# A change to a kernel

A Trainium2 kernel in raw Bass. Each change is traced through the code before it is run; then its result is given, and at the end why.

## The inputs

From the reference program:

~~~python
D_MODEL = 2048
BATCH = 1
SEQ = 256
DEPTH = 1
HEAD_DIM = 128
ROPE_THETA = 10000.0
Q_BLOCK = 128
LN_EPS = 1e-5
DEEPNORM_ALPHA = (2 * DEPTH) ** 0.25
DEEPNORM_BETA = (8 * DEPTH) ** -0.25
FFN_HIDDEN = 256 * ((8 * D_MODEL // 3 + 255) // 256)
NSA_HEADS = 8
NSA_KV_GROUPS = 2
NSA_HPG = NSA_HEADS // NSA_KV_GROUPS
CMP_BLOCK = 32
CMP_STRIDE = 16
CMP_HIDDEN = 2 * HEAD_DIM
SEL_BLOCK = 64
SEL_TOPK = 16
WIN = 512
DIL_PATTERNS = ((128, 1), (512, 4), (2048, 16))
N_DIL = len(DIL_PATTERNS)
DIL_HPG = 4
DIL_HEADS = N_DIL * DIL_HPG
NSA_Q_W = NSA_HEADS * HEAD_DIM
NSA_KV_W = NSA_KV_GROUPS * HEAD_DIM
NSA_GATE_W = NSA_HEADS * 3
DIL_W = DIL_HEADS * HEAD_DIM
IN_SIZES = (NSA_Q_W, NSA_KV_W, NSA_KV_W, NSA_KV_W, NSA_KV_W, NSA_KV_W, NSA_KV_W, NSA_GATE_W,
            DIL_W, DIL_W, DIL_W, D_MODEL, D_MODEL)
IN_WIDTH = sum(IN_SIZES)
BRANCH_A_W = NSA_HEADS * HEAD_DIM
BRANCH_B_W = DIL_HPG * HEAD_DIM
kernel_name = "hybrid_nsa_dilated_macaron_deepnorm"
~~~

The reference program's inputs, by name, type and shape:

~~~text
x: float32 [1, 256, 2048]
ffn1_w_gate: float32 [1, 2048, 5632]
ffn1_w_up: float32 [1, 2048, 5632]
ffn1_w_down: float32 [1, 5632, 2048]
ln_ffn1_g: float32 [1, 2048]
ln_ffn1_b: float32 [1, 2048]
w_in: float32 [1, 2048, 11288]
cmp_k_pos: float32 [1, 32, 128]
cmp_k_w1: float32 [1, 4096, 256]
cmp_k_w2: float32 [1, 256, 128]
cmp_v_pos: float32 [1, 32, 128]
cmp_v_w1: float32 [1, 4096, 256]
cmp_v_w2: float32 [1, 256, 128]
w_branch_a: float32 [1, 1024, 2048]
w_branch_b: float32 [1, 512, 2048]
w_o: float32 [1, 2048, 2048]
ln_mix_g: float32 [1, 2048]
ln_mix_b: float32 [1, 2048]
ffn2_w_gate: float32 [1, 2048, 5632]
ffn2_w_up: float32 [1, 2048, 5632]
ffn2_w_down: float32 [1, 5632, 2048]
ln_ffn2_g: float32 [1, 2048]
ln_ffn2_b: float32 [1, 2048]
~~~

## The kernel

This version passes the check below. Parts that the changes do not touch are left out, as marked.

~~~python
import itertools
from contextlib import ExitStack
import numpy as np
import concourse.bass as bass
from concourse import mybir
F32 = mybir.dt.float32
F32R = mybir.dt.float32r
ALU = mybir.AluOpType
ACT = mybir.ActivationFunctionType
AX_X = mybir.AxisListType.X
P = 128
D = 2048
TOKENS = 256
TILES = TOKENS // P
HEAD = 128
HIDDEN = 5632
COLS = 512
KT = D // P
FT = HIDDEN // P
RING = 4
SLOT_KT = 2
SLOT = SLOT_KT * COLS
LAG = 2
BANKS = 4
OUT_PIECES = ((0, 1024), (1024, 1536), (1536, D))
# ... lines 26 to 42 left out
GROUPS = 2
HPG = 4
NSA_HEADS = GROUPS * HPG
CMP_BLOCK, CMP_STRIDE = 32, 16
N_CMP = (TOKENS - CMP_BLOCK) // CMP_STRIDE + 1
CMP_HIDDEN = 2 * HEAD
CMP_SLOTS = CMP_BLOCK // SLOT_KT
N_BLK = GROUPS * N_CMP
WIDE = 66
V_ROW = 64
KV_ROWS = V_ROW + 2 * N_BLK
PATTERNS = ((128, 1), (512, 4), (2048, 16))
NSA_GATES = NSA_HEADS * 3
# ... lines 56 to 69 left out
CHUNK_END = {_o: _n for _n, (_o, _s) in enumerate(MIX_SEQ) if _s == (CMP_SLOTS if _o == "cmp" else 8) - 1}
ENDED = {_n: _o for _o, _n in CHUNK_END.items() if _o in range(len(MIX_ORDER))}
CMP_END = CHUNK_END["cmp"]
CMP_BANK = BANKS - 1
SLC, WINDOW, CMP, DIL = range(4)
Z_PIECES = ((0, 512), (512, 1024), (1024, 2048))
PIECES = 2 * SPLIT + KT // SLOT_KT - SPLIT
UNITS = [(SLC, 0, 40), (WINDOW, 0, 0), (SLC, 1, 0), (WINDOW, 1, 0), (CMP, 0, 0), (CMP, 1, 0),
# ... lines 78 to 86 left out
        self.k, self.uses, self.t, self.at, self.by_pos = 1, [1, 1, 0, 0], {}, {}, {}
# ... lines 88 to 90 left out
        self.k, self.bank, self.use = k, bank_, use
def plan():
    pl = Plan()
    def task(name, bank=None):
        b = pl.k % BANKS if bank is None else bank
        pl.t[name] = Task(pl.k, b, pl.uses[b])
# ... lines 97 to 108 left out
    def place(name, earliest):
        pos = earliest
        while pos in busy:
            pos += 1
        busy.add(pos)
        pl.at[name] = pos
        return pos
    place(("kcT",), 10)
    place(("vcT",), 11)
    place(("gates",), 24)
    place(("gatesT",), 30)
    place(("hidT",), CMP_END + 4)
    place(("kvcmp",), CMP_END + 11)
    scored = probs_read = pv_read = 0
    for u, (kind, g, ready) in enumerate(UNITS):
        first = max(ready, scored + 1)
        last = first
        if kind != WINDOW:
            for tile in range(TILES):
                last = place(("qT", u, tile), max(first, last))
        if kind == DIL or (kind == SLC and g == 0):
            for tile in range(TILES):
                last = place(("kT", u, tile), last)
        n_scores = 1 if kind == CMP else n_blocks(u)
        if kind == CMP:
            last = max(last, pl.at[("kvcmp",)])
        earliest = max(last + 5 if kind != WINDOW else scored + 1, probs_read - 1)
        for j in range(n_scores):
            earliest = place(("s", u, j), earliest)
# ... lines 138 to 161 left out
    for name, pos in pl.at.items():
# ... lines 163 to 190 left out
def build(nc, x, xT_c, vec_c, w1_gate, w1_up, w1_down, ln1_g, ln1_b, w_in, ck_w2, cv_w2, ckv_w1,
# ... lines 192 to 196 left out
    pl = plan()
    T = pl.t
    ctx = ExitStack()
    with ctx:
        def sb(name, shape, dt=F32, stack=ctx):
            return stack.enter_context(nc.sbuf_tensor(name, shape, dt))
        def sem(name):
            return ctx.enter_context(nc.semaphore(name))
        small = sb("small", [P, TILES * N_CMP + TILES + P])
# ... lines 206 to 210 left out
        at = 1152 + 4 * (160 + 128 + 128 + 48 + 16 + 8)
# ... lines 212 to 214 left out
        w_hi = sb("w_hi", [P, RING, SLOT], F32R)
        w_lo = sb("w_lo", [P, RING, SLOT], F32R)
        act_hi = sb("act_hi", [P, KT, TOKENS], F32R)
        act_lo = sb("act_lo", [P, KT, TOKENS], F32R)
        resid = sb("resid", [P, TILES, D])
        ln_nat = sb("ln_nat", [P, 2, D])
        over = ExitStack()
        cmp_sum = sb("cmp_sum", [KV_ROWS, CMP_HIDDEN], F32, over)
# ... lines 223 to 230 stand in the diff
        affine = sb("affine", [P, 2, 2, TOKENS])
        over = ExitStack()
        hT_hi = sb("hT_hi", [P, FT, TOKENS], F32R, over)
        hT_lo = sb("hT_lo", [P, FT, TOKENS], F32R, over)
        gate_t = sb("gate_t", [P, TILES, COLS], F32, over)
        hid = sb("hid", [P, TILES, COLS], F32, over)
        over.close()
        chunks_lo = sb("chunks_lo", [P, 8, TILES, COLS])
        over = ExitStack()
        oT_hi = sb("oT_hi", [P, 12, TOKENS], F32R, over)
        oT_lo = sb("oT_lo", [P, 12, TOKENS], F32R, over)
        over.close()
        over = ExitStack()
# ... lines 244 to 249 stand in the diff
        rot_k = sb("rot_k", [P, TILES, COLS])
        rot_tmp = sb("rot_tmp", [P, TILES, COLS])
        qT = sb("qT", [P, HPG, TOKENS])
        kT = sb("kT", [P, HPG, TOKENS])
        over = ExitStack()
        wg_both = sb("wg_both", [P, (KT - 1) * 2 * NSA_GATES + WIDE], F32R, over)
        over.close()
        s0 = sb("s0", [P, HPG, P])
        s1 = sb("s1", [P, HPG, TOKENS])
        pT = sb("pT", [P, 3, HPG, P])
        o_a = sb("o_a", [P, TILES, NSA_HEADS * HEAD])
        rope = sb("rope", [P, 2, TILES, HEAD])
        masks = sb("masks", [P, 3, TOKENS])
        wg_raw = o_a[:, 0, 0:KT * NSA_GATES]
        gate_sum = o_a[0:2 * NSA_GATES, 1, 0:TOKENS]
        fold_cmp = vec_rows[0:KV_ROWS, 0:2 * N_BLK]
        fold_gates = vec_rows[0:2 * NSA_GATES, 2 * N_BLK:2 * N_BLK + NSA_GATES]
# ... lines 267 to 270 left out
        blk_hi = [blk_both[:, :, V_ROW * v:V_ROW * v + N_BLK] for v in range(2)]
        blk_lo = [blk_both[:, :, V_ROW * v + N_BLK:V_ROW * v + 2 * N_BLK] for v in range(2)]
        negmax = sb("negmax", [P, len(UNITS) + 1, 8])
        sums = sb("sums", [P, len(UNITS) + 1, 8])
        dilw = sb("dilw", [P, 6, 3, 8])
        x_raw = chunks_lo[:, 0:4].rearrange("p a t (k n) -> p (a t k) n", n=TOKENS)
# ... lines 277 to 283 stand in the diff
        o_add = ln_nat[:, 1, 1024:1536].rearrange("p (h n) -> p h n", h=HPG)
        cw2 = ln_nat[:, 1, 1536:2048].rearrange("p (v k n) -> p v k n", v=2, k=2)
        cmp_mask = small[:, 0:TILES * N_CMP].rearrange("p (t n) -> p t n", t=TILES)
        any_seen = small[:, TILES * N_CMP:TILES * N_CMP + TILES]
        ident = small[:, TILES * N_CMP + TILES:]
        posT = vecT[:, 4 * KT:].rearrange("p (v j) -> p v j", v=2)
        by_token = [nc.dram_tensor(f"by_token{v}", [TOKENS, COLS], F32, kind="Internal").ap() for v in range(3)]
# ... lines 291 to 294 left out
        bank = ctx.enter_context(nc.psum_tensor("bank", [P, BANKS, 512], F32))
# ... lines 296 to 299 left out
        acc_emptied = [sem("acc_emptied0"), sem("acc_emptied1")]
        bank_filled = sem("bank_filled")
        bank_emptied = [sem(f"bank_emptied{b}") for b in range(BANKS)]
# ... lines 303 to 323 left out
        stats_done = sem("stats_done")
        roped = sem("roped")
        blk_ready = sem("blk_ready")
        blk_rounded = sem("blk_rounded")
        blk_split = sem("blk_split")
# ... lines 329 to 334 stand in the diff
        wg_split = sem("wg_split")
        max_ready = sem("max_ready")
        probs_ready = sem("probs_ready")
        o_ready = sem("o_ready")
        dil_shift = sem("dil_shift")
# ... lines 340 to 393 left out
        def round_slot(act, n0, i, per, s):
# ... lines 395 to 404 left out
            nc.scalar.activation(weights(n0, s if isinstance(i, int) and i == 0 else s + per)[0], raw[:, r, :],
                                 ACT.Copy).then_inc(hi_done, 1)
        def split_slot(dve, n0, i, per, s):
            r = (n0 + s) % RING
            hi, lo = weights(n0, s if isinstance(i, int) and i == 0 else s + per)
            dve.wait_ge(hi_done, i * per + (n0 + s + 1))
            nc.vector.tensor_tensor(lo, raw[:, r, :], hi.bitcast(F32), ALU.subtract).then_inc(lo_done, 1)
        def multiply_slot(pe, a_hi, a_lo, kt0, pair, first, last, n0, i, per, s, tiles=range(TILES)):
# ... lines 413 to 415 left out
            for k, tile in outs:
                o, at = acc[:, 2 * pair + tile, :], slice(tile * P, (tile + 1) * P)
                hi = b_hi[:, k * COLS:(k + 1) * COLS]
# ... lines 419 to 421 left out
            for k, tile in outs:
                o, at = acc[:, 2 * pair + tile, :], slice(tile * P, (tile + 1) * P)
                lo = b_lo[:, k * COLS:(k + 1) * COLS]
                mm = nc.tensor.matmul(o, a_hi[:, kt0 + k, at], lo, start=False, stop=last and k == SLOT_KT - 1)
            if TILES - 1 in tiles:
                mm.then_inc(slots_used, 1)
            elif last:
                mm.then_inc(tile0_full, 1)
# ... lines 430 to 436 left out
        def wait_filled(eng, t):
            eng.wait_ge(bank_filled, t.k + 1)
        def wait_bank_free(pe, t):
            if t.use:
                pe.wait_ge(bank_emptied[t.bank], t.use)
        def wait_moved(eng, t):
            eng.wait_ge(bank_emptied[t.bank], t.use + 1)
        def transpose_pair(src, col, b):
            for k in range(2):
                for tile in range(TILES):
                    mm = nc.tensor.transpose(bank[:, b, k * TOKENS + tile * P:k * TOKENS + (tile + 1) * P],
                                             src[:, tile, col + k * P:col + (k + 1) * P], ident)
            mm.then_inc(bank_filled, 1)
# ... lines 450 to 469 left out
        def round_pair(act, name, dst, scale=1.0):
            t = T[name]
            wait_filled(act, t)
            if name[0] == "oT" and name[1] >= 4:
                for d, v in zip(in_token_order(name, dst), by_class_in_bank(name)):
                    ins = nc.scalar.activation(d, v, ACT.Copy)
                ins.then_inc(hi_moved, 1)
                return
            nc.scalar.activation(dst, bank[:, t.bank, :], ACT.Copy, scale=scale).then_inc(hi_moved, 1)
        def split_pair(dve, name, dst, hi, scale=1.0):
            t = T[name]
            dve.wait_ge(hi_moved, moved[name] + 1)
            if name[0] == "oT" and name[1] >= 4:
                for d, v, h in zip(in_token_order(name, dst), by_class_in_bank(name), in_token_order(name, hi)):
                    ins = nc.vector.tensor_tensor(d, v, h.bitcast(F32), ALU.subtract)
                ins.then_inc(bank_emptied[t.bank], 1)
                return
            nc.vector.scalar_tensor_tensor(dst, bank[:, t.bank, :], scale, hi.bitcast(F32), ALU.mult,
                                           ALU.subtract).then_inc(bank_emptied[t.bank], 1)
        def norm_piece(f, p):
            if p >= 2 * SPLIT:
                j = p - SPLIT
                t = T[("x", f, j)]
                return t, 2 * j, bank[:, t.bank, :], affine[:, p % 2], slice(0, TOKENS)
            t, (tile, s) = T[("x", f, p // 2)], divmod(p, SPLIT)
            at = p % 2 * 2 * P
            return t, 2 * s, bank[:, t.bank, at:at + 2 * P], affine[:, p % 2, :, 0:P], slice(tile * P, (tile + 1) * P)
        w_gu = [(w1_gate, w1_up), (w2_gate, w2_up)]
# ... lines 498 to 503 stand in the diff
        for order, s in MIX_SEQ:
            if order not in range(len(MIX_ORDER)):
                mix_src.append(rows(ckv_w1)[:, 2 * s:2 * s + 2, :])
            else:
                col = MIX_ORDER[order][1]
                mix_src.append(rows(w_in)[:, 2 * s:2 * s + 2, col:col + COLS])
        for n in range(OUT_CHUNKS):
            for w, ns in ((w_a, 4), (w_b, 2)):
                mix_src += [rows(w)[:, 2 * s:2 * s + 2, n * COLS:(n + 1) * COLS] for s in range(ns)]
        for n in range(OUT_CHUNKS):
            mix_src += [rows(w_o)[:, 2 * s:2 * s + 2, n * COLS:(n + 1) * COLS] for s in range(8)]
        assert len(mix_src) == MIX_SLOTS + TAIL_SLOTS
        merge_at = {6 * n + 5 + 3: n for n in range(OUT_CHUNKS)}
        def gate_chunk(act, order):
            wait_acc_full(act, mix_slot + CHUNK_END[order] + 1)
            b = CHUNK_BUF[order]
            last = ("pv", 5, 1) if b == 0 else ("pv", 3, 1) if b < 3 else ("pv", 6, 1) if b >= 5 else ("qT", 5, 1)
# ... lines 521 to 523 left out
        def move_heads(act, name, t):
# ... lines 525 to 533 left out
            nc.scalar.activation(dst, src, ACT.Copy).then_inc(bank_emptied[t.bank], 1)
# ... lines 535 to 550 left out
        def store_piece(eng, tile, n):
            lo, hi = OUT_PIECES[n]
            eng.wait_ge(out_ready, tile * len(OUT_PIECES) + n + 1)
            eng.dma_start(out_t[:, tile, lo:hi], resid[:, tile, lo:hi]).then_inc(stored, 16)
        block = ctx.enter_context(nc.Block())
        @block.sync
        def _(sp):
            def load_x(j):
                sp.dma_start(pair_of(x_raw, 2 * j), xT_c[:, 2 * j * TOKENS:(2 * j + 2) * TOKENS]).then_inc(x_loaded[j], 16)
            def first_weights(s):
                h, pair = FIRST[s]
                src = rows(w_gu[0][h])[:, 2 * pair:2 * pair + 2, 0:COLS]
                sp.dma_start(raw[:, s, 0:COLS], src[:, 0, :]).then_inc(half_loaded[s], 16)
                sp.dma_start(raw[:, s, COLS:SLOT], src[:, 1, :]).then_inc(raw_loaded[s], 16)
# ... lines 565 to 575 left out
            def load_constants():
                sp.dma_start(ident, small_c[:, n_small:]).then_inc(small_loaded, 16)
# ... lines 578 to 601 left out
            for pos in range(MIX_SLOTS + TAIL_SLOTS):
# ... lines 603 to 616 left out
                for u in (7, 8):
# ... lines 618 to 623 left out
                    if pos == pl.at[("qT", u, 1)] + LAG + RING + 2:
                        wait_moved(sp, T[("qT", u, 1)])
# ... lines 626 to 655 left out
        def _(act):
# ... lines 657 to 675 left out
            def first_round(s):
                act.wait_ge(half_loaded[s], 16)
                nc.scalar.activation(w_hi[:, s, 0:COLS], raw[:, s, 0:COLS], ACT.Copy).then_inc(half_rounded, 1)
                act.wait_ge(raw_loaded[s], 16)
                nc.scalar.activation(w_hi[:, s, COLS:SLOT], raw[:, s, COLS:SLOT], ACT.Copy).then_inc(hi_done, 1)
            def round_h(f, i, half):
                t = T[("h", f, 0, half)]
                act.wait_ge(bank_filled, i * 2 + (t.k + 1 - 2))
                dst = hT_hi[:, bass.ds(i * 4 + (2 * half - 4), 2), :] if not isinstance(i, int) else \
                    hT_hi[:, i * 4 + 2 * half - 4:i * 4 + 2 * half - 2, :]
                nc.scalar.activation(dst, bank[:, half, :].rearrange("p (k n) -> p k n", k=2), ACT.Copy).then_inc(hi_moved, 1)
            def x_pairs(j):
                act.wait_ge(x_loaded[j], 16)
                nc.scalar.activation(pair_of(act_hi, 2 * j), pair_of(x_raw, 2 * j), ACT.Copy).then_inc(hi_moved, 1)
            def x_piece(f, p):
# ... lines 691 to 698 left out
                for k in range(2):
                    at = 32 * ln + kt + k
                    ins = nc.scalar.activation(mid[:, k], src[:, k * n:(k + 1) * n],
                                               ACT.Identity, bias=vecT[:, at + 16:at + 17], scale=vecT[:, at:at + 1])
                if p < 2 * SPLIT and p % 2 == 0:
                    ins.then_inc(first_half_affine, 1)
                    act.wait_ge(first_half_affine, SPLIT * ln + p // 2 + 1)
                else:
                    ins.then_inc(bank_emptied[t.bank], 1)
                    wait_moved(act, t)
                nc.scalar.activation(act_hi[:, kt:kt + 2, tok], mid, ACT.Copy).then_inc(hi_moved, 1)
# ... lines 710 to 749 left out
            for pos in range(MIX_SLOTS):
# ... lines 751 to 768 left out
                for name in pl.by_pos.get(pos - LAG, ()):
                    t = T[name]
                    if name[0] in ("kcT", "vcT"):
                        wait_filled(act, t)
                        nc.scalar.activation(kcvcT[:, int(name[0] == "vcT")].rearrange("p g n -> p (g n)"),
                                             bank[:, t.bank, :], ACT.Copy).then_inc(bank_emptied[t.bank], 1)
                    elif name[0] == "gates":
                        wait_filled(act, t)
                        nc.scalar.activation(gate_sum, bank[0:2 * NSA_GATES, t.bank, 0:TOKENS], ACT.Copy) \
                            .then_inc(bank_emptied[t.bank], 1)
                    elif name[0] == "gatesT":
                        wait_filled(act, t)
                        nc.scalar.activation(gates[:, :, :], bank[:, t.bank, 0:TILES * NSA_GATES]
                                             .rearrange("p (t n) -> p t n", t=TILES), ACT.Tanh, scale=0.5) \
                            .then_inc(bank_emptied[t.bank], 1)
                    elif name[0] == "kvcmp":
                        wait_filled(act, t)
# ... lines 786 to 795 stand in the diff
                        wait_filled(act, t)
                        p_ = UNITS[name[1]][1]
                        act.wait_ge(resid_ready, 1)
                        nc.scalar.activation(o_dil[p_][:, name[2], :], bank[:, t.bank, :], ACT.Copy) \
                            .then_inc(bank_emptied[t.bank], 1)
# ... lines 801 to 806 left out
                if pos == pl.at[("pv", len(UNITS) - 1, 1)] + LAG + 2:
# ... lines 808 to 828 left out
        def _(dve):
            steps = [0]
            def link(ins):
                steps[0] += 1
                ins.then_inc(dve_step, 1)
                dve.wait_ge(dve_step, steps[0])
            def gu_chunk(f, i, peel):
                per = 2 * GU_SLOTS
                for s in range(2 * GU_SLOTS):
# ... lines 838 to 852 left out
                    if s == (GATE_END if peel and f == 0 else GU_SLOTS - 1) + LAG:
                        dve.wait_ge(gate_tanh, i + (GU_CHUNKS * f + 1))
                        nc.vector.scalar_tensor_tensor(gate_t[:, :, :], gate_t[:, :, :], 1.0, acc_pair(0), ALU.add,
                                                       ALU.mult).then_inc(acc_emptied[0], 1)
            def up_half(f, i):
# ... lines 858 to 860 left out
                if not (isinstance(i, int) and i == 1):
                    dve.wait_ge(bank_filled, i * 2 + (T[("h", f, 0, 0)].k - 2))
                nc.vector.tensor_tensor(hid[:, :, :], gate_t[:, :, :], acc_pair(1), ALU.mult).then_inc(acc_emptied[1], 1)
            def split_h(f, i, half):
# ... lines 865 to 869 left out
                nc.vector.tensor_tensor(hT_lo[:, k0, :], bank[:, half, :].rearrange("p (k n) -> p k n", k=2),
                                        hT_hi[:, k0, :].bitcast(F32), ALU.subtract).then_inc(bank_emptied[half], 1)
            def x_pairs(j):
                dve.wait_ge(hi_moved, moved[("x", 0, j)] + 1)
                nc.vector.tensor_tensor(pair_of(act_lo, 2 * j), pair_of(x_raw, 2 * j), pair_of(act_hi, 2 * j).bitcast(F32),
                                        ALU.subtract).then_inc(x_split, 1)
            def split_piece(f, p):
                _, kt, _, mid, tok = norm_piece(f, p)
                dve.wait_ge(hi_moved, moved[("x", f, p)] + 1)
                nc.vector.tensor_tensor(act_lo[:, kt:kt + 2, tok], mid, act_hi[:, kt:kt + 2, tok].bitcast(F32),
                                        ALU.subtract).then_inc(lo_pairs, 1)
            def residual(which, step):
# ... lines 882 to 887 left out
                ins = nc.vector.tensor_tensor(v, v, w, (ALU.mult, ALU.add)[part])
                if step < 2 * OUT_CHUNKS - 1:
                    link(ins)
                else:
                    ins.then_inc(resid_ready, 1)
            def add_chunk(f, i, c, unit, n_slots, slot0, acc0):
# ... lines 894 to 897 left out
                nc.vector.scalar_tensor_tensor(resid[:, :, cs], resid[:, :, cs], ALPHA * unit, acc_pair(pair), ALU.mult,
                                               ALU.add).then_inc(acc_emptied[pair], 1)
# ... lines 900 to 1049 left out
            def maxima(u):
# ... lines 1051 to 1053 left out
                if kind == CMP:
                    v = s0[:, 0, 0:8 * N_CMP].rearrange("p (e n) -> p e n", e=8)
                    link(nc.vector.tensor_reduce(negmax[:, u, :], v, AX_X, ALU.max))
                    nc.vector.tensor_tensor(v, v, negmax[:, u, :].unsqueeze(2).broadcast_to([P, 8, N_CMP]),
                                            ALU.subtract).then_inc(max_ready, 1)
# ... lines 1059 to 1061 left out
                nc.vector.tensor_scalar(negmax[:, u, :], negmax[:, u, :], -SCALE, None, ALU.mult).then_inc(max_ready, 1)
# ... lines 1063 to 1073 left out
            def add_values(name, t):
# ... lines 1075 to 1082 left out
                if kind == SLC:
                    nc.vector.tensor_tensor(dst, src, c, ALU.mult).then_inc(bank_emptied[t.bank], 1)
                    wait_moved(dve, t)
                else:
                    tmp = o_add[:, :, :]
                    nc.vector.tensor_tensor(tmp, src, c, ALU.mult).then_inc(bank_emptied[t.bank], 1)
                    wait_moved(dve, t)
                    unit_out[0] += 1
                    nc.vector.tensor_tensor(dst, dst, tmp, ALU.add).then_inc(o_ready, 1)
                    dve.wait_ge(o_ready, unit_out[0])
            first_row = 7
            def dilated_shift():
                dve.wait_ge(probs_ready, exps_before[-1])
                dve.wait_ge(o_by_class, 6 * 16)
                rows_ = [negmax[:, first_row + v, :] for v in range(3)]
                link(nc.vector.tensor_tensor(dilw[:, 2, 0], rows_[0], rows_[1], ALU.min))
                link(nc.vector.tensor_tensor(dilw[:, 2, 0], dilw[:, 2, 0], rows_[2], ALU.min))
                nc.vector.tensor_tensor(dilw[:, 0], dilw[:, 2, 0:1].broadcast_to([P, 3, 8]), negmax[:, first_row:first_row + 3, :],
                                        ALU.subtract).then_inc(dil_shift, 1)
# ... lines 1102 to 1108 left out
            def dilated_part(p_):
# ... lines 1110 to 1117 left out
                if p_ == 2:
                    nc.vector.tensor_tensor(o_b, o_b, o_dil[2], ALU.add).then_inc(ob_ready, 1)
# ... lines 1120 to 1131 left out
            def rope_sum(dst, heads):
                nc.vector.tensor_tensor(dst, dst, rot_tmp[:, :, 0:heads * HEAD], ALU.add).then_inc(roped, 1)
            def take_chunk(order, step):
# ... lines 1135 to 1155 left out
                heads = 2 if kind == "kv" else HPG
                w = heads * HEAD
                if step == 0:
                    rope_sines(src[:, :, 0:w], heads)
                elif step == 1:
                    if kind == "kv":
                        link(nc.vector.tensor_copy(dst[:, :, w:], src[:, :, w:]))
                    rope_cosines(src[:, :, 0:w], dst[:, :, 0:w], heads).then_inc(emptied, 1)
                else:
                    dve.wait_ge(emptied, c // 2 + 1)
                    rope_sum(dst[:, :, 0:w], heads)
            last_pv = pl.at[("pv", len(UNITS) - 1, 1)] + LAG
            for pos in range(MIX_SLOTS):
                if pos >= SPLIT:
                    split_slot(dve, mix_slot, 0, 0, pos)
                if SPLIT <= pos < GU_SLOTS:
                    split_piece("mix", pos + SPLIT)
                if 10 <= pos < 10 + 2 * OUT_CHUNKS:
                    residual(0, pos - 10)
# ... lines 1175 to 1182 stand in the diff
                        nc.vector.tensor_tensor(c, r[:, 0:N_BLK], r[:, N_BLK:], ALU.add).then_inc(folds_ready, 1)
                    r = ident[0:2 * NSA_GATES, 0:2 * NSA_GATES]
                    nc.vector.tensor_tensor(fold_gates, r[:, 0:NSA_GATES], r[:, NSA_GATES:], ALU.add).then_inc(folds_ready, 1)
                if pos == 18:
                    dve.wait_ge(wg_rounded, 1)
                    nc.vector.tensor_tensor(wg_lo, wg_raw.rearrange("p (t n) -> p t n", n=NSA_GATES), wg_hi.bitcast(F32),
                                            ALU.subtract).then_inc(wg_split, 1)
                if pos in (25, 31):
                    v = (pos - 25) // 6
                    dve.wait_ge(blk_rounded, v + 1)
                    nc.vector.tensor_tensor(blk_lo[v], blk[:, :, :, :].rearrange("p j g n -> p j (g n)"),
                                            blk_hi[v].bitcast(F32), ALU.subtract).then_inc(blk_split, 1)
                if pos == CMP_END + LAG:
                    wait_acc_full(dve, mix_slot + CMP_END + 1)
                    for v in range(2):
# ... lines 1198 to 1212 stand in the diff
                        take_chunk(order, step)
                for name in pl.by_pos.get(pos - LAG, ()):
                    t = T[name]
                    if name[0] == "s":
                        mask_scores(name, t)
                    elif name[0] == "pT":
                        _, u, j = name
                        wait_filled(dve, t)
# ... lines 1221 to 1227 stand in the diff
                                .then_inc(bank_emptied[t.bank], 1)
                    elif name[0] == "pv" and UNITS[name[1]][0] != DIL:
                        add_values(name, t)
                    elif name[0] == "oT":
                        j = name[1]
                        split_pair(dve, name, pair_of(oT_lo, 2 * j), pair_of(oT_hi, 2 * j))
                    elif name[0] == "gatesT":
                        wait_moved(dve, t)
                        link(nc.vector.tensor_scalar(gates[:, :, :], gates[:, :, :], 0.5, 0.5, ALU.mult, ALU.add))
                    elif name[0] == "hidT":
                        gx, gt = gelu_x[:, 0], gelu_x[:, 1]
                        wait_filled(dve, t)
                        nc.vector.tensor_copy(gx, bank[:, t.bank, 0:2 * 2 * N_BLK]).then_inc(bank_emptied[t.bank], 1)
                        wait_moved(dve, t)
                        link(nc.vector.tensor_tensor(gt, gx, gx, ALU.mult))
                        link(nc.vector.tensor_scalar(gt, gt, 0.044715, 1.0, ALU.mult, ALU.add))
                        nc.vector.tensor_tensor(gt, gt, gx, ALU.mult).then_inc(gelu_in, 1)
# ... lines 1245 to 1257 left out
            def merge_a(n):
# ... lines 1259 to 1262 left out
                nc.vector.scalar_tensor_tensor(rot_tmp[:, :, :], chunk_buf(first_gate + n), 1.0, acc_pair(ca), ALU.add,
                                               ALU.mult).then_inc(acc_emptied[0], 1)
            def merge_b(n):
# ... lines 1266 to 1270 left out
                nc.vector.scalar_tensor_tensor(v_[:, :, :], chunk_buf(first_gate + 4 + n), 1.0, acc_pair(cb), ALU.add,
                                               ALU.mult).then_inc(acc_emptied[1], 1)
                dve.wait_ge(acc_emptied[0], ca // 2 + 1)
                dve.wait_ge(acc_emptied[1], cb // 2 + 1)
                nc.vector.tensor_tensor(v_[:, :, :], rot_tmp[:, :, :], v_[:, :, :], ALU.add).then_inc(merged, 1)
# ... lines 1276 to 1303 left out
        def _(pe):
            def norm_task(f, j):
                t, ln = T[("x", f, j)], 1 if f == 1 else 0
                if j < SPLIT:
# ... lines 1308 to 1310 left out
                    for k in range(4):
                        mm = nc.tensor.transpose(bank[:, t.bank, k * P:(k + 1) * P],
                                                 resid[:, tile, (4 * q + k) * P:(4 * q + k + 1) * P], ident)
                    mm.then_inc(bank_filled, 1)
# ... lines 1315 to 1318 left out
            def keep_warm(n):
                for _ in range(n):
                    mm = nc.tensor.matmul(bank[:, 3, 0:P], hid[:, 0, 0:P], hid[:, 0, 0:P], start=True, stop=True)
                mm.then_inc(bank_filled, 1)
# ... lines 1323 to 1327 left out
            def first_chunk_slot(n, s, pair):
                b_hi, b_lo = w_hi[:, n % RING, :], w_lo[:, n % RING, :]
                outs = [(acc[:, 2 * pair + tile, :], slice(tile * P, (tile + 1) * P)) for tile in range(TILES)]
                for k in range(SLOT_KT):
                    hi = b_hi[:, k * COLS:(k + 1) * COLS]
# ... lines 1333 to 1343 left out
                for k in range(SLOT_KT):
                    for o, at in outs:
                        mm = nc.tensor.matmul(o, act_hi[:, 2 * s + k, at], b_lo[:, k * COLS:(k + 1) * COLS], start=False,
                                              stop=s == GU_SLOTS - 1 and k == SLOT_KT - 1)
                mm.then_inc(slots_used, 1)
# ... lines 1349 to 1369 left out
            def h_task(f, i, half):
# ... lines 1371 to 1373 left out
                if not (isinstance(i, int) and i - 1 + t.use == 0):
                    pe.wait_ge(bank_emptied[half], i + (t.use - 1))
# ... lines 1376 to 1415 left out
            def heads_T(src, t):
                wait_bank_free(pe, t)
                for h, v in enumerate(src):
                    mm = nc.tensor.transpose(bank[:, t.bank, h * P:(h + 1) * P], v, ident)
                mm.then_inc(bank_filled, 1)
            def gate_products(t):
# ... lines 1422 to 1425 left out
                for k in range(KT):
                    both = wg_both[:, k * 2 * NSA_GATES:k * 2 * NSA_GATES + WIDE]
                    nc.tensor.matmul(o, both, act_hi[:, k, :], start=k == 0, stop=False)
                    mm = nc.tensor.matmul(o, both, act_lo[:, k, :], start=False, stop=k == KT - 1)
                mm.then_inc(bank_filled, 1)
            def gates_back(t):
# ... lines 1432 to 1434 left out
                for tile in range(TILES):
                    mm = nc.tensor.matmul(bank[:, t.bank, tile * NSA_GATES:(tile + 1) * NSA_GATES],
                                          gate_sum[:, tile * P:(tile + 1) * P], fold_gates, start=True, stop=True)
                mm.then_inc(bank_filled, 1)
            def cmp_hidden(t):
# ... lines 1440 to 1442 left out
                for k in range(2):
                    mm = nc.tensor.matmul(bank[:, t.bank, k * 2 * N_BLK:(k + 1) * 2 * N_BLK], cmp_sum[:, k * P:(k + 1) * P],
                                          fold_cmp, start=True, stop=True)
                mm.then_inc(bank_filled, 1)
            def cmp_out(t):
                pe.wait_ge(gelu_out, 1)
                pe.wait_ge(cw2_loaded, 32)
                wait_bank_free(pe, t)
                for k in range(2):
# ... lines 1452 to 1459 stand in the diff
                kind, g, _ = UNITS[u]
                if kind == CMP:
                    buffered(3 + g)
                    src = chunk_buf(3 + g)
# ... lines 1464 to 1466 left out
                heads_T([src[:, tile, h * HEAD:(h + 1) * HEAD] for h in range(HPG)], t)
            def keys(name, t):
                _, u, tile = name
                kind, g, _ = UNITS[u]
                if kind == SLC:
                    pe.wait_ge(roped, 2)
                    src = [chunk_buf(1 + h // 2)[:, tile, h % 2 * HEAD:(h % 2 + 1) * HEAD] for h in range(HPG)]
# ... lines 1474 to 1477 left out
            def scores(name, t):
# ... lines 1479 to 1481 left out
                for tile in range(TILES):
                    wait_moved(pe, T[("qT", owner, tile)])
# ... lines 1484 to 1489 left out
                if kind == CMP:
                    wait_moved(pe, T[("kvcmp",)])
# ... lines 1492 to 1496 left out
                if kind == CMP:
                    for tile in range(TILES):
                        for h in range(HPG):
                            e = tile * HPG + h
                            mm = nc.tensor.matmul(bank[:, t.bank, e * N_CMP:(e + 1) * N_CMP], qT[:, h, tile * P:(tile + 1) * P],
                                                  kcmpT[:, g * N_CMP:(g + 1) * N_CMP], start=True, stop=True)
                elif by_class(u):
                    at = slice(j * P, (j + 1) * P)
                    for h in range(HPG):
                        mm = nc.tensor.matmul(bank[:, t.bank, h * P:(h + 1) * P], qT[:, h, at], kT[:, h, at],
                                              start=True, stop=True)
                elif j < 2:
                    for h in range(2 * j, 2 * j + 2):
                        o = (h - 2 * j) * TOKENS
                        mm = nc.tensor.matmul(bank[:, t.bank, o:o + TOKENS], qT[:, h, P:TOKENS], key(h, 0, TOKENS),
                                              start=True, stop=True)
                else:
                    for h in range(HPG):
                        mm = nc.tensor.matmul(bank[:, t.bank, h * P:(h + 1) * P], qT[:, h, 0:P], key(h, 0, P),
                                              start=True, stop=True)
                mm.then_inc(bank_filled, 1)
            def probs_T(name, t):
# ... lines 1519 to 1521 left out
                if UNITS[u][0] == CMP:
                    n = HPG * N_CMP
                    mm = nc.tensor.transpose(bank[0:n, t.bank, 0:P], s0[:, 0, 0:TILES * HPG * N_CMP][:, j * n:(j + 1) * n], ident)
                else:
                    for h in range(HPG):
# ... lines 1527 to 1530 left out
                        mm = nc.tensor.transpose(bank[:, t.bank, h * P:(h + 1) * P], v, ident)
                mm.then_inc(bank_filled, 1)
            def values(name, t):
                _, u, tile = name
                kind, g, _ = UNITS[u]
                for j in range(n_blocks(u)):
                    wait_moved(pe, T[("pT", u, j)])
                if kind == CMP:
                    wait_moved(pe, T[("kvcmp",)])
                elif by_class(u):
                    pe.wait_ge(v_by_class[g - 1], 2 * 16)
                elif kind == DIL:
                    buffered(7 + 3 * g)
                else:
# ... lines 1545 to 1552 stand in the diff
                    if kind == DIL:
                        v, c0 = chunk_buf((5 if by_class(u) else 7) + 3 * g), h * HEAD
                    else:
                        v, c0 = chunk_buf(1 if kind == SLC else 2), 256 + g * HEAD
                    parts = [(tile, tile)] if by_class(u) else [(2, 0)] if tile == 0 else [(0, 0), (1, 1)]
                    for n, (j, kt) in enumerate(parts):
                        mm = nc.tensor.matmul(o, pT[:, j, h, :], v[:, kt, c0:c0 + HEAD], start=n == 0,
                                              stop=n == len(parts) - 1)
                mm.then_inc(bank_filled, 1)
# ... lines 1562 to 1596 left out
            def cmp_slot(s, n):
# ... lines 1598 to 1607 left out
                for k, (both, cs) in enumerate(steps):
                    mm = nc.tensor.matmul(o, both, b_lo[:, cs], start=False, stop=s == CMP_SLOTS - 1 and k == SLOT_KT - 1)
                mm.then_inc(slots_used, 1)
# ... lines 1611 to 1656 left out
        def _(pool):
            steps = [0]
            def link(ins):
                steps[0] += 1
                ins.then_inc(pool_step, 1)
                pool.wait_ge(pool_step, steps[0])
            pool.wait_ge(consts_loaded, 16)
            for v in range(2):
# ... lines 1665 to 1667 left out
                for g in range(GROUPS):
                    windows = kcvcT[:, v, g, :].rearrange("p (m r) -> p r m", r=CMP_STRIDE)
                    for a in range(2):
                        js = slice(16 * a, 16 * a + 16)
                        ins = nc.gpsimd.tensor_tensor(
# ... lines 1673 to 1702 left out
~~~

## The check

Each version is built for the chip and then run in the instruction-level simulator with its race detector on. The run must end, and the outputs must be finite and agree with the reference within bounds. A version can fail by a data race, a semaphore race, a deadlock, NaN or inf, wrong values, a read of memory that it has not written, or a refusal by the build. The simulator fills memory that was never written with NaN and refuses most reads of bytes that still belong to an earlier tile.

## Change 1, to the kernel above

~~~diff
--- before.py
+++ after.py
@@ -223,8 +223,7 @@
         gelu_x = sb("gelu_x", [P, 2, 2 * 2 * N_BLK], F32, over)
         hidT = sb("hidT", [P, 2, 2, N_BLK], F32, over)
         kcmpT = sb("kcmpT", [P, GROUPS * N_CMP], F32, over)
-        own_head = sb("own_head", [HPG * N_CMP, HPG], F32, over)
-        hid4 = sb("hid4", [P, 2, GROUPS, HPG * N_CMP], F32, over)
+        own_head = sb("own_head", [KV_ROWS, HPG], F32, over)
         gates = sb("gates", [P, TILES, NSA_GATES], F32, over)
         coef = sb("coef", [P, 2, 8], F32, over)
         over.close()
@@ -244,6 +243,11 @@
         kcvcT = sb("kcvcT", [P, 2, GROUPS, TOKENS], F32, over)
         blk = sb("blk", [P, CMP_BLOCK, GROUPS, N_CMP], F32, over)
         blk_both = sb("blk_both", [P, CMP_BLOCK, KV_ROWS], F32R, over)
+        over.close()
+        over = ExitStack()
+        v_both = sb("v_both", [P, 2, GROUPS, HPG, HEAD], F32R, over)
+        hid4 = sb("hid4", [P, 2, GROUPS, 2 * V_ROW], F32, over)
+        pT_cmp = sb("pT_cmp", [P, TILES, P], F32R, over)
         over.close()
         chunks_hi = sb("chunks_hi", [P, 6, TILES, COLS])
         rot_q = sb("rot_q", [P, TILES, COLS])
@@ -277,7 +281,6 @@
         def chunk_buf(order):
             b = CHUNK_BUF[order]
             return chunks_lo[:, b] if b < 8 else chunks_hi[:, b - 8]
-        vcmp = chunks_lo[0:HPG * N_CMP, 0].rearrange("p g (h n) -> p g h n", h=HPG)
         o_dil = [ln_nat[:, 0, 0:1024], ln_nat[:, 0, 1024:2048], ln_nat[:, 1, 0:1024]]
         o_dil = [v.rearrange("p (t n) -> p t n", t=TILES) for v in o_dil]
         o_b = ln_nat[:, 1, 1024:2048].rearrange("p (t n) -> p t n", t=TILES)
@@ -329,6 +332,7 @@
         gelu_in = sem("gelu_in")
         gelu_tanh = sem("gelu_tanh")
         gelu_out = sem("gelu_out")
+        vcmp_rounded = sem("vcmp_rounded")
         folds_ready = sem("folds_ready")
         pads_zeroed = sem("pads_zeroed")
         wg_rounded = sem("wg_rounded")
@@ -498,6 +502,8 @@
         w_dn = [w1_down, w2_down]
         def rows(w):
             return w.rearrange("(t p) n -> p t n", p=P)
+        def values_in_bank(t, rows_):
+            return bank[0:rows_, t.bank, 2 * P:2 * P + GROUPS * HEAD].rearrange("p (g n) -> p g n", g=GROUPS)
         def bank_use(name, i):
             return i + T[name].use
         mix_src = []
@@ -786,10 +792,9 @@
                         nc.scalar.activation(kcmpT[:, :], bank[:, t.bank, 0:GROUPS * N_CMP], ACT.Copy, scale=0.5)
                         act.wait_ge(folds_ready, 4)
                         for h in range(HPG):
-                            ins = nc.scalar.activation(vcmp[:, :, h, :], bank[0:HPG * N_CMP, t.bank, 2 * P:2 * P + GROUPS * HEAD]
-                                                       .rearrange("p (g n) -> p g n", g=GROUPS), ACT.Copy,
+                            ins = nc.scalar.activation(v_both[0:KV_ROWS, 0, :, h, :], values_in_bank(t, KV_ROWS), ACT.Copy,
                                                        scale=own_head[:, h:h + 1])
-                        ins.then_inc(bank_emptied[t.bank], 1)
+                        ins.then_inc(vcmp_rounded, 1)
                     elif name[0] in ("qT", "kT"):
                         move_heads(act, name, t)
                     elif name[0] == "pv" and UNITS[name[1]][0] == DIL:
@@ -1175,8 +1180,9 @@
                 if pos == 12:
                     for v in (wg_both[:, KT * 2 * NSA_GATES:], blk_both[:, :, 2 * N_BLK:V_ROW]):
                         nc.vector.memset(v.bitcast(F32), 0.0).then_inc(pads_zeroed, 1)
-                    heads = ident[0:HPG * N_CMP, 0:HPG * N_CMP].rearrange("p (h n) -> p h n", h=HPG)
-                    link(nc.vector.tensor_reduce(own_head[:, :], heads, AX_X, ALU.add))
+                    for at in (slice(0, V_ROW), slice(V_ROW, KV_ROWS)):
+                        heads = ident[at, at.start:at.start + HPG * N_CMP].rearrange("p (h n) -> p h n", h=HPG)
+                        link(nc.vector.tensor_reduce(own_head[at, :], heads, AX_X, ALU.add))
                     nc.vector.tensor_scalar(own_head[:, :], own_head[:, :], 0.5, None, ALU.mult).then_inc(folds_ready, 1)
                     for v in range(2):
                         r, c = ident[0:KV_ROWS, V_ROW * v:V_ROW * v + 2 * N_BLK], fold_cmp[:, v * N_BLK:(v + 1) * N_BLK]
@@ -1198,15 +1204,26 @@
                         at = slice(V_ROW * v, V_ROW if v == 0 else KV_ROWS)
                         ins = nc.vector.tensor_copy(cmp_sum[at, :], bank[at, CMP_BANK, v * CMP_HIDDEN:(v + 1) * CMP_HIDDEN])
                     ins.then_inc(bank_emptied[CMP_BANK], 1)
+                    nc.vector.memset(pT_cmp[:, :, :].bitcast(F32), 0.0)
+                    link(nc.vector.memset(hid4[:, :, :, :], 0.0))
                 if pos == pl.at[("hidT",)] + LAG + 2:
                     dve.wait_ge(gelu_tanh, 1)
                     link(nc.vector.scalar_tensor_tensor(hidT[:, :, :, :].rearrange("p k v n -> p (k v n)"), gelu_x[:, 1], 1.0,
                                                         gelu_x[:, 0], ALU.add, ALU.mult))
                     for k in range(2):
                         for g in range(GROUPS):
-                            one = hidT[:, k, 1, g * N_CMP:(g + 1) * N_CMP].unsqueeze(1).broadcast_to([P, HPG, N_CMP])
-                            ins = nc.vector.tensor_copy(hid4[:, k, g].rearrange("p (h n) -> p h n", h=HPG), one)
+                            one = hidT[:, k, 1, g * N_CMP:(g + 1) * N_CMP].unsqueeze(1).unsqueeze(1)
+                            twice = hid4[:, k, g].rearrange("p (c m) -> p c m", c=2)[:, :, 0:HPG * N_CMP]
+                            ins = nc.vector.tensor_copy(twice.rearrange("p c (h n) -> p c h n", h=HPG),
+                                                        one.broadcast_to([P, 2, HPG, N_CMP]))
                     ins.then_inc(gelu_out, 1)
+                if pos == pl.at[("kvcmp",)] + LAG + 1:
+                    t, n = T[("kvcmp",)], HPG * N_CMP
+                    dve.wait_ge(vcmp_rounded, 1)
+                    for h in range(HPG):
+                        ins = nc.vector.scalar_tensor_tensor(v_both[0:n, 1, :, h, :], values_in_bank(t, n), own_head[0:n, h:h + 1],
+                                                             v_both[0:n, 0, :, h, :].bitcast(F32), ALU.mult, ALU.subtract)
+                    ins.then_inc(bank_emptied[t.bank], 1)
                 for step in range(3):
                     order = ENDED.get(pos - LAG - step, -1)
                     if order >= 0 and MIX_ORDER[order][0] in ("kv", "q", "k", "v"):
@@ -1221,7 +1238,10 @@
                         if u:
                             wait_filled(dve, T[("pv", u - 1, 1)])
                         if UNITS[u][0] == CMP:
-                            nc.vector.tensor_copy(pT[0:HPG * N_CMP, j, 0], bank[0:HPG * N_CMP, t.bank, 0:P]) \
+                            n = HPG * N_CMP
+                            hi, lo = pT_cmp[0:n, j, :], pT_cmp[V_ROW:V_ROW + n, j, :]
+                            link(nc.vector.tensor_copy(hi, bank[0:n, t.bank, 0:P]))
+                            nc.vector.tensor_tensor(lo, bank[0:n, t.bank, 0:P], hi.bitcast(F32), ALU.subtract) \
                                 .then_inc(bank_emptied[t.bank], 1)
                         else:
                             nc.vector.tensor_copy(pT[:, j], bank[:, t.bank, :].rearrange("p (h n) -> p h n", h=HPG)) \
@@ -1452,8 +1472,8 @@
                     nc.tensor.matmul(bank[:, t.bank, 0:N_BLK], cw2[:, 0, k, :], hidT[:, k, 0, :], start=k == 0, stop=k == 1)
                 for g in range(GROUPS):
                     for k in range(2):
-                        mm = nc.tensor.matmul(bank[0:HPG * N_CMP, t.bank, 2 * P + g * HEAD:2 * P + (g + 1) * HEAD],
-                                              hid4[:, k, g, :], cw2[:, 1, k, :], start=k == 0, stop=k == 1)
+                        mm = nc.tensor.matmul(bank[0:KV_ROWS, t.bank, 2 * P + g * HEAD:2 * P + (g + 1) * HEAD],
+                                              hid4[:, k, g, 0:KV_ROWS], cw2[:, 1, k, :], start=k == 0, stop=k == 1)
                 mm.then_inc(bank_filled, 1)
             def queries(name, t):
                 _, u, tile = name
@@ -1545,8 +1565,10 @@
                     buffered(1 if kind == SLC else 2)
                 wait_bank_free(pe, t)
                 if kind == CMP:
-                    nc.tensor.matmul(bank[:, t.bank, :], pT[0:HPG * N_CMP, tile, 0, :],
-                                     vcmp[:, g].rearrange("p h n -> p (h n)"), start=True, stop=True).then_inc(bank_filled, 1)
+                    for v, n in enumerate((KV_ROWS, HPG * N_CMP)):
+                        mm = nc.tensor.matmul(bank[:, t.bank, :], pT_cmp[0:n, tile, :],
+                                              v_both[0:n, v, g].rearrange("p h n -> p (h n)"), start=v == 0, stop=v == 1)
+                    mm.then_inc(bank_filled, 1)
                     return
                 for h in range(HPG):
                     o = bank[:, t.bank, h * P:(h + 1) * P]
~~~

### Trace

Step 1. Hunks in order.
- `own_head` grows from 60 to 124 rows. `hid4` leaves the first overlay, so `gates` and `coef` move down 960 bytes.
- A new overlay before `chunks_hi` holds `v_both`, `hid4`, `pT_cmp`.
- `vcmp` (in `chunks_lo[:, 0]`) goes.
- New semaphore `vcmp_rounded`; new helper `values_in_bank`.
- ACT's kvcmp branch writes `v_both` half 0 and increments `vcmp_rounded`, no longer `bank_emptied`.
- DVE pos 12: `own_head` is built in two row ranges.
- DVE at `CMP_END + LAG`: two memsets. The `hid4` copies are duplicated. A new block at kvcmp + LAG + 1 writes `v_both` half 1 and frees the bank.
- DVE's pT branch for CMP writes `pT_cmp` hi and lo.
- PE: `cmp_out` uses 124 columns; `values` for CMP issues two matmuls.

Step 2. Numbers. N_CMP = (256-32)//16+1 = 15, N_BLK = 30, HPG*N_CMP = 60, KV_ROWS = 64+60 = 124. The new overlay in bytes per partition: `v_both` 2*2*4*128*4 = 8192 at 0..8192; `hid4` 2*2*128*4 = 2048 up to 10240; `pT_cmp` 1024 up to 11264. `chunks_hi` is 6*4096 = 24576, so it sets the size and no space is added. All three alias `chunks_hi[0]`, `[1]` and `[2]`, and also the dead `kcvcT` (4096), `blk` (3840) and `blk_both` (15872).

Step 3. Is row padding defined? `own_head` rows 0..63 come from `ident[0:64, 0:60]` (rows 60..63 give 0) and rows 64..123 from `ident[64:124, 64:124]`; both are linked before the 0.5 scale. `hid4` is zeroed, linked, then filled at columns 0..59 and 64..123, so columns 60..63 are 0. The product fills bank rows 0..123, and ACT writes `v_both[0:124, 0]` whole. `pT_cmp` is zeroed, then rows 0..59 hold hi and 64..123 lo. The first matmul gives (hi+lo)*v_hi; the second, rows 0..59, gives hi*v_lo. The arithmetic is right and no row is unwritten.

Step 4. Operand legality. The lo subtraction reads `bank[0:n]` in PSUM and `hi` in SBUF, both from partition 0, and writes from partition 64. The Trainium skill's PSUM page allows one PSUM tensor input, and the VectorE page's different-quadrant hang needs two SBUF tensor inputs, absent here. The new `scalar_tensor_tensor` has one PSUM tensor, one SBUF tensor and an SBUF scalar, all from partition 0. The `hid4` copy has three free dims (2, 4, 15) on both sides. Outputs are 512 fp32 columns, one bank. Legal.

Step 5. kvcmp's bank. `start=k == 0` for g=1 clears bits after g=0 has finished its k=1, so no open group is lost. ACT reads, then increments `vcmp_rounded`; DVE waits for 1, reads, and its last instruction increments `bank_emptied[t.bank]`. One increment replaces one, so counts hold. `scores` and `values` use `wait_moved(pe, T[("kvcmp",)])`, which now follows ACT and then DVE, covering `kcmpT` and both halves of `v_both`.

Step 6. Can the later release lock PE up? DVE at kv+3 needs hi_done kv+4. The ring of 4 means ACT needs slot kv-1 used, and PE has passed that when it issues kvcmp at kv. A bank's next use by rotation is four tasks on. No cycle is seen.

Step 7. Do the new buffers begin in dead memory? The memsets follow `wait_acc_full(dve, mix_slot + CMP_END + 1)`, so the cmp matmuls that read `blk_both` have finished. ACT's write to `v_both` waits for kvcmp's fill, behind `gelu_out`, itself behind those matmuls and hence behind the `blk` chain. Closed at that end.

Step 8. `pT_cmp` between units 4 and 5: `wait_filled(dve, T[("pv", u - 1, 1)])` stands before unit 5's write, so unit 4's reads have ended. Hi to lo is linked, and `values` waits for both pT tasks.

Step 9. Do the new buffers end before `chunks_hi` is written? `vcmp` lay in buffer 0, protected to the end by gate_chunk's `("pv", 5, 1) if b == 0`. `v_both` now lies in buffers 8 and 9. The printed uses of orders: 1 and 2 are kv, 3 and 4 the NSA queries, 5+3g onward the dilated q, k, v. Orders 8, 9, 10 therefore belong to unit 7. `chunk_buf` sends b >= 8 to `chunks_hi[:, b - 8]`. The table CHUNK_BUF and MIX_SEQ are left out; the ordinary reading is order 8 in buffer 8, with chunks 8 slots each.

Step 10. When is order 8 taken? With orders 0..8 and the 16 cmp slots before its end, it ends at 16+72-1 = 87. DVE's `take_chunk` runs at 87+LAG+step; step 1, at 90, calls `rope_cosines(..., dst...)`, writing 4096 bytes if `dst` is the chunk buffer. Order 9 follows at 98.

Step 11. When does unit 5 last read `v_both`? `place` gives one task per position, and unit 0 starts at 40: qT 40, 41, kT 42, 43, then scores from 43+5 = 48. Positions 44..47 are not used by these units. If pT and pv are placed likewise (that part is left out), units 0..5 hold 12+8+10+8+7+7 = 52 tasks, with hidT and kvcmp competing for positions. So pv(5,1) is at 95 or later even without stalls, and the wait from scores to probabilities pushes it past 100. That is after DVE iteration 90.

Step 12. What would be read? Unit 5 reads `v_both[:, 0, 1]`, bytes 2048..4096, inside buffer 8, by then holding rotated dilated queries. Half 1, at 4096..8192, is overwritten by order 9. No printed line makes `take_chunk` wait for pv(5,1), and the hunks leave the chunk mapping alone. The contents would be finite. PE at slot 95 runs behind DVE's split of that slot, after iteration 90, so a stale-content error is likelier than an unordered pair, though a read at 98 or so could also race with order 9.

Step 13. Counterweight: the gate chunks' graded waits (`pv 3,1`, `qT 5,1`, `pv 5,1`, `pv 6,1`) could mean that some gates are computed before orders 8..10, which would push these writes past pv(5,1). A permuted CHUNK_BUF could do the same. The lines that decide are left out.

Step 14. Weighing. The split arithmetic, semaphore chain, padding and legality all close. The open fault is lifetime: `v_both` sits in the first chunks of `chunks_hi`, and under the sequential order those are refilled before the compressed units finish. The forecast is finite wrong values, with a race as the second form and a pass if the unseen order postpones orders 8 and 9.

Verdict before the run: it gives wrong values (chance of passing: 43 in 100).

### Result

The version failed with a data race.

~~~text
RaceCondition: Single-core race (core 0)
WRITE(v_both) without proper synchronization with prior op WRITE(chunks_hi) which is DVE instruction #560, but this WRITE is only synchronized with DVE instructions through #556.
Prior Instruction I-4498 : DVE TensorTensor wait:S[acc_emptied0]>=18 out=[dt.float32@chunks_hi_set:[[6144, 128], [1, 1024]]] in=[dt.float32@chunks_hi_set:[[6144, 128], [1, 1024]], dt.float32@rot_tmp_set:[[1024, 128], [1, 1024]]] op=AluOpType.add  update:S[roped]++1
Current Instruction I-2488 : ACT Activation wait:S[folds_ready]>=4 out=[dt.float32r@v_both_set:[[2048, 124], [512, 2], [1, 128]]] in=[dt.float32@bank_set+256:[[2048, 124], [1, 256]], 0, dt.float32@own_head_set:[[4, 124], [1, 1]], 0] func=ActivationFunctionType.Copy 
~~~

## Trying a fix

ACT's `v_both` write (I-2488, waiting `folds_ready` >= 4) overlaps an earlier DVE #560 write of `chunks_hi`. That add runs over 1024 elements of the first chunk, updates `roped` and waits `acc_emptied0` >= 18, so it is `rope_sum`, and its chunk is likely order 8. ACT is synchronized only through #556. Step 9 found this memory, but steps 10 to 12 expected the queries to land after `v_both`; here they are there first, so a wait would only let ACT destroy them. The new overlay before `chunks_hi` set this off; `pT_cmp` in it shares the slip. A repair that moves the overlay whole can use 11264 bytes dead from `CMP_END` through pv(5,1). `ln_nat[:, 0]` and `ln_nat[:, 1, 0:1024]` are idle between `residual(0, ...)` and the `o_dil` copies of units 6 to 8.

~~~diff
--- before.py
+++ after.py
@@ -218,4 +218,9 @@
         act_lo = sb("act_lo", [P, KT, TOKENS], F32R)
         resid = sb("resid", [P, TILES, D])
+        over = ExitStack()
+        v_both = sb("v_both", [P, 2, GROUPS, HPG, HEAD], F32R, over)
+        hid4 = sb("hid4", [P, 2, GROUPS, 2 * V_ROW], F32, over)
+        pT_cmp = sb("pT_cmp", [P, TILES, P], F32R, over)
+        over.close()
         ln_nat = sb("ln_nat", [P, 2, D])
         over = ExitStack()
@@ -244,9 +249,4 @@
         blk = sb("blk", [P, CMP_BLOCK, GROUPS, N_CMP], F32, over)
         blk_both = sb("blk_both", [P, CMP_BLOCK, KV_ROWS], F32R, over)
-        over.close()
-        over = ExitStack()
-        v_both = sb("v_both", [P, 2, GROUPS, HPG, HEAD], F32R, over)
-        hid4 = sb("hid4", [P, 2, GROUPS, 2 * V_ROW], F32, over)
-        pT_cmp = sb("pT_cmp", [P, TILES, P], F32R, over)
         over.close()
         chunks_hi = sb("chunks_hi", [P, 6, TILES, COLS])
~~~

The three buffers take bytes 0 to 11264 of the 16384 in `ln_nat`, below `o_add` at 12288 and `cw2` at 14336, so the space total stays. The memsets follow the residual steps on DVE, and ACT's write follows `gelu_out` through PE. The `o_dil` copies wait for a fill that PE issues after unit 5. The risks are a left-out use of `ln_nat` in that span and a second fault in the split chain that this race hid; both look small. Chance of passing: 83 in 100.

The patched version passed the check.

The run confirms that the three buffers raise no reported hazard in `ln_nat`; it was not run on a chip. The patch cures the fault: the shared bytes are gone and no wait is added. No part of the change is given up. Two points stay unproven: that `pT_cmp` also shared the slip, since the message names only `v_both`, and that `ln_nat` is idle throughout, which rests partly on left-out lines.

## Why change 1 failed

The rule that decides is the race detector's: two accesses to the same bytes, at least one of them a write, need an order, and a wait supplies one only through the instructions it covers. In ACT's kvcmp branch neither `wait_filled(act, t)` nor `folds_ready` at 4 covers the rope sum. Before the change, `vcmp` stood in `chunks_lo[:, 0]`, away from this chunk. A chip would likely be harmed too: if the chunk is order 8, whose queries unit 7 still needs, whichever writes second destroys the other's live value. That the chunk is order 8 rests on left-out tables.

The trace in hindsight. Step 7 went wrong: it asked whether the new buffers begin in dead memory and closed after `blk_both` and `blk` only, "Closed at that end", leaving out `chunks_hi` itself. Step 9 then asked only whether the buffers end before a chunk arrives.

Steps 10 to 12 never placed kvcmp. By step 10's own numbers the rope sum is at 87+2+2 = 91, while kvcmp is placed at `CMP_END + 11` or later and ACT handles it LAG later; these two were not compared. ACT's `wait_filled` reaches DVE only through PE, for example by `gelu_out`, so the question was whether `rope_sum` comes before the last DVE instruction that this chain covers. The message answers no, and its prior write is the reverse of the order that step 12 assumed.

Step 12's ground for preferring wrong values, that PE "runs behind DVE's split", concerns PE's read, not ACT's write. The shared-bytes suspicion was right. Its other pair, a read against order 9, is gone in the patched version, which has no `v_both` in `chunks_hi`.

To carry over. When a new buffer is overlaid on storage that is used elsewhere, check that every earlier write and read of those bytes, on each engine, is ordered before the new buffer's first write and that the old data is dead by then, and not only that the later writers come after the last read of the new data.
